# A change to a kernel

A Trainium2 kernel in raw Bass. Each change is traced through the code before it is run; then its result is given, and at the end why.

## The inputs

From the reference program:

~~~python
D_MODEL = 1024
BATCH = 1
SEQ = 256
DEPTH = 2
DEC_BATCH = 8
DEC_SEQ = 4
PAST_LEN = 2048
PAGE_SIZE = 128
N_A_LAYERS = (DEPTH + 1) // 2
N_B_LAYERS = DEPTH // 2
N_VRES = max(N_B_LAYERS - 1, 0)
CHUNK = 128
A_WIDTH = 2 * D_MODEL
A_GROUPS = 8
A_GROUP_DIM = A_WIDTH // A_GROUPS
HEAD_DIM = 64
N_HEADS = D_MODEL // HEAD_DIM
LORA_W = 64
LORA_A = 64
LORA_V = 32
LORA_G = 160
D_FF = 2816
N_EXPERTS = 8
TOP_K = 2
RMS_EPS = 1e-6
LN_EPS = 1e-5
GN_EPS = 64e-5
kernel_name = "gmlp_chunk_rwkv7_hybrid_step"
~~~

The reference program's inputs, by name, type and shape:

~~~text
x_prompt: float32 [1, 256, 1024]
x_sample: float32 [8, 4, 1024]
state_shift: float32 [1, 8, 1024]
state_wkv: float32 [1, 8, 16, 64, 64]
norm_mix_g: float32 [2, 1024]
norm_ffn_g: float32 [2, 1024]
norm_out_g: float32 [1024]
a_w_in: float32 [1, 1024, 4096]
a_b_in: float32 [1, 4096]
a_ln_g: float32 [1, 2048]
a_ln_b: float32 [1, 2048]
a_w_s: float32 [1, 8, 128, 128]
a_b_s: float32 [1, 8, 128]
a_w_out: float32 [1, 2048, 1024]
b_mu: float32 [1, 6, 1024]
b_w_rkv: float32 [1, 3, 1024, 1024]
b_w0: float32 [1, 1024]
b_w1: float32 [1, 1024, 64]
b_w2: float32 [1, 64, 1024]
b_a0: float32 [1, 1024]
b_a1: float32 [1, 1024, 64]
b_a2: float32 [1, 64, 1024]
b_v0: float32 [0, 1024]
b_v1: float32 [0, 1024, 32]
b_v2: float32 [0, 32, 1024]
b_g1: float32 [1, 1024, 160]
b_g2: float32 [1, 160, 1024]
b_k_k: float32 [1, 1024]
b_k_a: float32 [1, 1024]
b_r_k: float32 [1, 16, 64]
b_lnx_g: float32 [1, 1024]
b_lnx_b: float32 [1, 1024]
b_w_out: float32 [1, 1024, 1024]
f_w_gate: float32 [1, 1024, 2816]
f_w_up: float32 [1, 1024, 2816]
f_w_down: float32 [1, 2816, 1024]
m_router: float32 [1, 1024, 8]
m_w_gate: float32 [1, 8, 1024, 2816]
m_w_up: float32 [1, 8, 1024, 2816]
m_w_down: float32 [1, 8, 2816, 1024]
~~~

## The kernel

This version passes the check below. Parts that the changes do not touch are left out, as marked.

~~~python
from contextlib import ExitStack
import concourse.bass as bass
from concourse import mybir
ALU = mybir.AluOpType
ACT = mybir.ActivationFunctionType
AX_X = mybir.AxisListType.X
F32 = mybir.dt.float32
F32R = mybir.dt.float32r
I32 = mybir.dt.int32
U32 = mybir.dt.uint32
P = 128
D, DC = 1024, 8
NP_, NB, NS = 256, 8, 4
SMP = NB * NS
T = NP_ + SMP
# ... lines 16 to 26 left out
SLOT = 2048
RING = 4
MRING = 8
ARENA = 49328
FRING = 3
# ... lines 32 to 34 left out
def trunk_kernel(nc, a, out):
    with ExitStack() as ctx:
        def sb(name, shape, dt=F32):
            return ctx.enter_context(nc.sbuf_tensor(name, shape, dt))
        def sem(name):
            return ctx.enter_context(nc.semaphore(name))
        banks = [ctx.enter_context(nc.psum_tensor(f"bank{i}", [P, 512], F32)) for i in range(8)]
# ... lines 42 to 51 left out
        with nc.sbuf_tensor("arena", [P, ARENA], F32) as arena:
            pass
        with ExitStack() as ff:
            def sbf(name, shape, dt=F32R):
                return ff.enter_context(nc.sbuf_tensor(name, shape, dt))
            fring = sbf("fring", [P, RING, SLOT], F32)
# ... lines 58 to 60 left out
            fw = [(sbf(f"fwH{i}", [P, SLOT]), sbf(f"fwL{i}", [P, SLOT])) for i in range(FRING)]
            sgF = sbf("sgF", [P, 4, T], F32)
            hfF = sbf("hfF", [P, 4, T], F32)
        with ExitStack() as first:
            def sba(name, shape, dt=F32R):
                return first.enter_context(nc.sbuf_tensor(name, shape, dt))
            lowW = [sba(f"lowW{i}", [P, SLOT]) for i in range(RING)]
# ... lines 68 to 72 left out
            bsH, bsL = sba("bsH", [P, G, T]), sba("bsL", [P, G, T])
            sba("skip_b", [P, 19200], F32)
            inW2 = sba("inW2", [P, 1024])
        with ExitStack() as second:
            def sbb(name, shape, dt=F32R):
                return second.enter_context(nc.sbuf_tensor(name, shape, dt))
            sbb("skip_c", [P, RING * SLOT], F32)
            outW0 = sbb("outW0", [P, SLOT])
            sbb("skip_d", [P, 256], F32)
            outW2 = sbb("outW2", [P, SLOT])
            sbb("skip_e", [P, 25216], F32)
            outW1 = sbb("outW1", [P, SLOT])
        with ExitStack() as third:
            third.enter_context(nc.sbuf_tensor("skip_f", [P, 19712], F32))
            vP = third.enter_context(nc.sbuf_tensor("vP", [P, AC, T], F32))
        with ExitStack() as fourth:
            def sbd(name, shape, dt=F32R):
                return fourth.enter_context(nc.sbuf_tensor(name, shape, dt))
            sbd("skip_h", [P, RING * SLOT + 2 * DC * T], F32)
            xvL, xkL, xkH = [sbd(name, [P, DC, T]) for name in ("xvL", "xkL", "xkH")]
# ... lines 93 to 98 stand in the diff
        hH, hL = [sb(name, [P, FC, CAP], F32R) for name in ("hH", "hL")]
        with nc.sbuf_tensor("ytk", [P, 3, 2, D], F32) as ytk:
            pass
        rows2 = sb("xrow", [P, 2, D])
        xrow = rows2[0:CAP]
        xgH, xgL = [sb(name, [P, DC, 2 * CAP], F32R) for name in ("xgH", "xgL")]
        ytk_rest = sb("ytk_rest", [P, 4 * D - 4 * DC * CAP])
        emem = sb("emem", [P, 1024])
        xtk = sb("xtk", [P, 3, D])
        yS = sb("yS", [P, D])
        sgE = sb("sgE", [P, 512])[0:CAP]
        outg = sb("outg", [P, D])
        hS = sb("hS", [P, 2, 512])[0:CAP]
        Sx = sb("Sx", [P, 3, 2 * CAP])
        Dh = nc.dram_tensor("token_rows", (T, D), F32, kind="Internal").ap()
        Dy = nc.dram_tensor("expert_rows", (E_ * CAP + 1, D), F32, kind="Internal").ap()
        def view(off, n, pattern=None, parts=P, mem=None, **kw):
            v = (arena if mem is None else mem)[0:parts, off:off + n]
            return v.rearrange(pattern, **kw) if pattern else v
        def tokens(off, chunks=DC):
            return view(off, chunks * T, "p (c t) -> p c t", c=chunks)
        def slot(i, pattern, parts=P, n=SLOT, off=0, **kw):
            return view(i * SLOT + off, n, pattern, parts=parts, **kw)
        B = [RING * SLOT + DC * T * k for k in range(10)]
# ... lines 123 to 133 left out
            return vec[:, col[name] + c:col[name] + c + 1]
        hT = tokens(B[0])
        uT = tokens(B[3], AC)
        vT = tokens(B[5], AC)
        inW = [x.rearrange("p (k n) -> p k n", k=DC) for x in (*inW01, inW2)]
        outW = [x.rearrange("p (k n) -> p k n", k=AC) for x in (outW1, outW0, outW2)]
        lnG = view(B[7], AW)
        lnB = view(B[7] + AW, AW)
        bsB = tokens(B[9])
        vtok = view(TOK, 3 * AW, "p (i n) -> p i n", i=3)
        xtok = view(TOK + 3 * AW, 3 * D, "p (i n) -> p i n", i=3)
        wsT = view(CHN, G * P, "p (g t) -> p g t", g=G)
        wsraw = view(CHN + G * P, G * P, "p (g t) -> p g t", g=G)
        wsS = view(CHN + 2 * G * P, G * SMP, "p (g t) -> p g t", g=G)
        lnst = view(CHN + 2 * G * P + G * SMP, 3 * 4 * 6, "p (i q s) -> p i q s", i=3, q=4)
        lnmv = view(CHN + 2 * G * P + G * SMP + 72, 6, "p (i s) -> p i s", i=3)
        lnrs = view(CHN + 2 * G * P + G * SMP + 78, 6, "p (i s) -> p i s", i=3)
        xstat = view(CHN + 2 * G * P + G * SMP + 84, 9, "p (k i) -> p k i", k=3)
        xnrow = view(TOK, 3 * D, "p (i n) -> p i n", i=3)
# ... lines 153 to 158 stand in the diff
        wa = slot(WA % RING, "p (k n) -> p k n", n=DC * P, k=DC)
        wa_mu = view(B[8], DC * P, "p (k n) -> p k n", k=DC)
        kkT = tokens(B[1])
        t1T = tokens(B[0])
        rkT = tokens(B[2])
        bonT = tokens(B[3])
        yT = tokens(B[7])
        ysq = view(CHN + 1024, 4 * T, "p (c t) -> p c t", c=4)
        rstd = tokens(B[0])
        KtT, BtT = tokens(B[0]), tokens(B[9])
        tok = view(TOK, 9 * D, "p (m i n) -> p m i n", m=3, i=3)
        Vk, Kk, Bk = tok[:, 0], tok[:, 1], tok[:, 2]
        MS = view(0, RING * SLOT, "p (s i h t) -> p s i h t", s=4, i=2, h=H)
        KL, BL, KA, BA = range(4)
        XT = view(B[0], 2 * D, "p (i h t) -> p i h t", i=2, h=H)
        X = view(B[0] + 2048, D, "p (h t) -> p h t", h=H)
        T1 = view(B[0] + 3072, D, "p (f h t) -> p f h t", f=2, h=8)
        St = view(CHN, 2 * 512, "p (b c i) -> p b c i", b=2, c=DC)
        W1 = view(CHN + 1024, D, "p (x c i) -> p x c i", x=2, c=DC)
# ... lines 178 to 234 left out
        S = {}
        for name in """const pool_order vec_in x_in wsS_in vec_ready tr_ready xt_ready sq_ready
            norm_sum rms_ready rinv_ready h_ready f_hi f_lo f_xh f_xl bias_lo sq_sum gr_ready ws_tr ws_copied ws_masked z_ready gelu_done
            v_tr v_evac v_aggr std_ready v_rstd v_norm mix_ready mix_done ao_ready ffg_ready ffu_ready
            sg_ready hf_ready fd_ready masks end_tr end_rows shift_out xx_ready mx_ready
            lo1_ready lo1_done lo2_ready lo2_done kvr_ready kvr_done kk_raw kk_sq kn_ready kn_root kk_chain
# ... lines 241 to 254 left out
        for n in range(16):
            q = (n + 8) % 16
            piece([(lambda s: slot(s, "p (k n) -> p k n", k=DC), w_in[:, :, 256 * q:256 * q + 256])],
                  "z_ready", 2 * n + 2)
        w_ao = a["a_w_out"][0].rearrange("(k p) n -> p k n", p=P)
        for c in range(DC):
            piece([(lambda s: slot(s, "p (k n) -> p k n", k=AC), w_ao[:, :, P * c:P * c + P])],
# ... lines 262 to 264 left out
        for q in range(11):
            for w, name in ((w_g, "ffg_ready"), (w_u, "ffu_ready")):
                piece([(lambda s: fring[:, s, :].rearrange("p (k n) -> p k n", k=DC), w[:, :, 256 * q:256 * q + 256])],
                      "f_lo", W_LO + 2 * q + (name == "ffu_ready") + 1)
        w_d = a["f_w_down"][0].rearrange("(k p) n -> p k n", p=P)
        for c in range(DC):
            for hf in range(2):
                piece([(lambda s: fring[:, s, 0:11 * P].rearrange("p (k n) -> p k n", k=11),
                        w_d[:, 11 * hf:11 * hf + 11, P * c:P * c + P])], "f_lo", W_LO + 22 + 2 * c + hf + 1)
        piece([(lambda s: slot(s, "p (k n) -> p k n", n=DC * P, k=DC)[:, :, 0:LW], a["b_w1"][0].rearrange("(k p) n -> p k n", p=P)),
               (lambda s: slot(s, "p (k n) -> p k n", n=DC * P, k=DC)[:, :, LW:P], a["b_a1"][0].rearrange("(k p) n -> p k n", p=P))],
              "lo1_ready", 1)
        piece([(lambda s: slot(s, "p (k n) -> p k n", n=DC * LG, k=DC), a["b_g1"][0].rearrange("(k p) n -> p k n", p=P))],
              "lo1_ready", 2)
        piece([(lambda s: slot(s, None, parts=LW, n=D), a["b_w2"][0]),
               (lambda s: slot(s, None, n=D, off=D)[LW:P], a["b_a2"][0])], "lo2_ready", 16)
        for m, i in enumerate((1, 2, 0)):
            w = a["b_w_rkv"][0, i].rearrange("(k p) n -> p k n", p=P)
            for q in range(4):
                piece([(lambda s: slot(s, "p (k n) -> p k n", k=DC), w[:, :, 256 * q:256 * q + 256])],
                      "kvr_ready", 8 * m + 2 * q + 2)
        piece([(lambda s: slot(s, None, n=D), a["b_g2"][0, 0:P]),
               *[(lambda s, q=q: slot(s, None, n=D, off=D)[32 * q:32 * q + 32], a["b_g2"][0, P:LG]) for q in range(4)]],
              "g_ready", DC)
        w = a["b_w_out"][0].rearrange("(k p) n -> p k n", p=P)
        for q in range(4):
            piece([(lambda s: slot(s, "p (k n) -> p k n", k=DC), w[:, :, 256 * q:256 * q + 256])],
# ... lines 292 to 298 left out
        KV, KV_HI, KV_XH, KV_XL = 65, 78, 46, 54
        def f_words(n):
            return SLOT if n < 22 else 11 * P
# ... lines 302 to 434 left out
        def vec_rows(eng, lo, hi):
            at = 0
            for name, n in VEC_ROWS:
# ... lines 438 to 443 left out
                if lo <= at < hi:
                    eng.dma_start(vecrows[at % P:at % P + n, at // P, :], flat).then_inc(S["vec2_in" if lo else "vec_in"], 16)
                at += n
        block = ctx.enter_context(nc.Block())
        @block.sync
        def _(sp):
# ... lines 450 to 452 left out
            def stream(lo, hi):
                for n in range(lo, hi):
# ... lines 455 to 544 left out
        def _(pool):
# ... lines 546 to 596 left out
                                         pattern=[[1, width]], channel_multiplier=-1))
            step(g.tensor_scalar(mskS[SB], mskS[0:SMP], -1.0, None, ALU.mult))
            step(g.tensor_tensor(msk, mskW[:, :, 0:64], mskW[:, :, 64:128], ALU.add))
            step(g.tensor_tensor(lvl, lvlW[:, :, :, 0:64], lvlW[:, :, :, 64:128], ALU.add))
            step(g.tensor_tensor(id64, ident[:, 0:64], ident[:, 64:128], ALU.add))
            bm = bmask[0:SMP]
            step(g.memset(bm, 1.0))
            step(g.affine_select(out=bm, in_=bm, compare_op=ALU.is_ge, fill=0.0, base=0,
                                 pattern=[[-NS, NB]], channel_multiplier=1))
            step(g.affine_select(out=bm, in_=bm, compare_op=ALU.is_ge, fill=0.0, base=NS - 1,
                                 pattern=[[NS, NB]], channel_multiplier=-1))
            step(g.tensor_copy(bmask[SB], bm))
            step(g.memset(segm, 1.0))
            step(g.memset(segm[:, 0:NP_].rearrange("p (n s) -> p n s", s=CH)[:, :, 0:1], 0.0))
            g.memset(segm[:, NP_:T].rearrange("p (n s) -> p n s", s=NS)[:, :, 0:1], 0.0).then_inc(S["masks"], 1)
            norm_add(1, tokens(B[2]))
            norm_add(2, tokens(B[7]))
            pool.wait_ge(landed[WA % RING], arrival[WA])
            mu_wa = vec[:, col["b_mu"] + 24:col["b_mu"] + 40].rearrange("p (i k) -> p k i", i=2)
# ... lines 616 to 621 stand in the diff
            pool.wait_ge(S["rb_ready"], DC)
            g.tensor_copy(XT, bc(id64, 1, [P, 2 * H, 64]).rearrange("p (i h) t -> p i h t", i=2)).then_inc(S["masks"], 1)
            pool.wait_ge(S["masks"], 3)
            g.tensor_copy(XTq[SB], bc(id64[SB, SMP:2 * SMP], 1, [SMP, H, SMP])).then_inc(S["masks"], 1)
            def key_blocks(p):
                kk = Kk[0:2 * SMP, 2, P * p:P * p + P].rearrange("p (x j) -> p x j", x=2)
                g.tensor_tensor(KBx[:, p % 2], bc(kk, 2, [2 * SMP, 2, NB, HD]),
                                bc(bmask.unsqueeze(1), 3, [2 * SMP, 2, NB, HD]), ALU.mult).then_inc(S["q_pool"], 1)
                q_wait(pool, "q_kb", p)
            pool.wait_ge(S["masks"], 4)
            pool.wait_ge(S["bon_ready"], DC)
            for c in range(DC):
                g.tensor_scalar(bonT[:, c, :], bonT[:, c, :], vcol("b_lnx_b", c), None, ALU.add).then_inc(S["gn_add"], 1)
            pool.wait_ge(S["gn_add"], DC)
            pool.wait_ge(S["sc_ready"], 16)
            key_blocks(0)
            key_blocks(1)
            for st in steps:
                if st[0] == "q_qs":
# ... lines 641 to 715 left out
        def _(act):
# ... lines 717 to 730 left out
            def a_raw(n):
                return slot((n // 2) % RING, "p (k n) -> p k n", k=DC)[:, :, P * (n % 2):P * (n % 2) + P]
            def a_w_high(n):
# ... lines 734 to 737 left out
                nc.scalar.activation(inW[n % 3], a_raw(n), ACT.Copy).then_inc(S["f_hi"], 1)
            def o_w_high(c):
# ... lines 740 to 746 left out
                nc.scalar.activation(outW[c % 3], slot(c % RING, "p (k n) -> p k n", k=AC), ACT.Copy) \
                    .then_inc(S["f_hi"], 1)
            nc.scalar.activation(onesR[:, :], ones[:, :], ACT.Copy)
            a_w_high(0)
            a_w_high(1)
            for c in range(DC):
                act.wait_ge(S["tr_ready"], c + 2)
                nc.scalar.activation(inH[:, c, :], banks[c][:, 0:T], ACT.Copy, scale=vcol("norm_mix_g", c)) \
                    .then_inc(S["h_ready"], 1)
            a_w_high(2)
            for g_ in range(32):
# ... lines 758 to 760 left out
                if g_ == 28:
                    act.wait_ge(S["v_norm"], 3)
                    nc.scalar.activation(bsH[:, :, :], bsB, ACT.Copy).then_inc(S["std_ready"], 1)
# ... lines 764 to 774 left out
            def f_w_high(n):
# ... lines 776 to 784 left out
                nc.scalar.activation(fw[n % FRING][0][:, 0:w], fring[:, (F_GU + n) % RING, 0:w], ACT.Copy) \
                    .then_inc(S["f_hi"], 1)
            o_w_high(1)
            for c in range(AC):
# ... lines 789 to 791 left out
                nc.scalar.activation(vH[:, c, :], vP[:, c, :], ACT.Copy).then_inc(S["f_xh"], 1)
            for c in range(DC):
# ... lines 794 to 796 left out
                nc.scalar.activation(fxH[:, c, :], xT[:, c, :], ACT.Copy, scale=vcol("norm_ffn_g", c)) \
                    .then_inc(S["f_xh"], 1)
# ... lines 799 to 801 left out
            for n in range(FPIECES):
# ... lines 803 to 806 left out
                if n == 0:
                    norm_root(1)
                if n and n % 2 == 0 and n <= 22:
                    for j in range(2):
                        m = n - 2 + j
                        act.wait_ge(S["hf_ready"], m + 1)
                        nc.scalar.activation(fhH[:, m, :], hfF[:, m % 4, :], ACT.Copy).then_inc(S["f_xh"], 1)
                if n % 2 == 1 and n < 22:
                    for j in range(2):
                        m = n - 1 + j
                        act.wait_ge(S["gr_ready"], m + 1)
                        nc.scalar.activation(sgF[:, m % 4, :], sgF[:, m % 4, :], ACT.Silu).then_inc(S["sg_ready"], 1)
            norm_act(2, tokens(B[7]))
            s_ = nc.scalar
            s_.preload_act_table_set("sigmoid_and_others")
            for hf in range(2):
                act.wait_ge(S["end_tr"], hf + 1)
                s_.activation(shrow[:, 512 * hf:512 * hf + 512], banks[4 + hf][0:1 + NB, :], ACT.Copy) \
                    .then_inc(S["end_rows"], 1)
            def kv_w_high(j):
# ... lines 827 to 833 stand in the diff
                    s_.activation((xkH, xvH)[m][:, c, :], (m1T, m0T)[m][:, c, :], ACT.Copy).then_inc(S["f_xh"], 1)
            kv_w_high(0)
            act.wait_ge(S["masks"], 1)
            act.wait_ge(S["lo1_ready"], 1)
            s_.activation(lw1, banks[0][0:LW, 0:T], ACT.Tanh).then_inc(S["lo1_done"], 1)
            s_.activation(la1, banks[0][LW:P, 0:T], ACT.Copy).then_inc(S["lo1_done"], 1)
            kv_x_high(0)
            act.wait_ge(S["lo1_ready"], 2)
            s_.activation(lg1[:, 0, :], banks[2][:, 0:T], ACT.Sigmoid).then_inc(S["lo1_done"], 1)
            s_.activation(lg1[:, 1, :], banks[3][:, 0:T], ACT.Copy).then_inc(S["lo1_done"], 1)
            def decay_rate(n):
                act.wait_ge(S["lo2_ready"], n + 1)
                dst, name = (aT, "b_a0") if n % 2 else (dT, "b_w0")
                s_.activation(dst[:, n // 2, :], banks[4 + n % 4][:, 0:T], ACT.Sigmoid, bias=vcol(name, n // 2)) \
                    .then_inc(S["lo2_done"], 1)
            for m in range(4):
                decay_rate(m)
            kv_w_high(1)
            for n in range(16):
                act.wait_ge(S["kvr_ready"], n + 1)
                dst = (kT[:, n % 8, :], vfT[:, n % 8, :])[n // 8]
                s_.activation(dst, banks[n % 4][:, 0:T], ACT.Copy).then_inc(S["kvr_done"], 1)
                if n < 3:
                    for m in range(4 * n + 4, 4 * n + 8):
                        decay_rate(m)
                if n == 0:
                    act.wait_ge(S["lo1_ready"], 3)
                    s_.activation(lg1[:, 1, :], banks[3][:, 0:T], ACT.Sigmoid).then_inc(S["lo1_done"], 1)
                    kv_w_high(2)
                if n == 1:
# ... lines 864 to 875 stand in the diff
            act.wait_ge(S["kn_root"], DC + 1)
# ... lines 877 to 882 stand in the diff
            s_.activation(t1T, t1T, ACT.Exp, scale=DECAY).then_inc(S["exp_ready"], 1)
            for n in range(18):
                act.wait_ge(S["tk_tr"], n + 1)
                m, i, q = n // 6, n % 6 // 2, n % 2
                rows = TILES[i][1]
                dst = Kk[SB, 2] if (m, i) == (1, 2) else tok[0:rows, (0, 2, 1)[m], i]
                s_.activation(dst[:, 512 * q:512 * q + 512], banks[4 + n % 2][0:rows, :], ACT.Copy).then_inc(S["tk_act"], 1)
            for st in steps:
                k = st[0]
                if k == "x0":
                    i = st[1]
                    for x in range(2):
                        for f in range(2):
                            act.wait_ge(S["xt_tr"], 2 * i + f + 1)
                            dst = XT[:, i, 8 * f:8 * f + 8, :] if x else X[:, 8 * f:8 * f + 8, :]
                            s_.activation(dst, banks[1 + 3 * f + x][:, :].rearrange("p (h t) -> p h t", h=8), ACT.Copy) \
                                .then_inc(S["x0_ready"], 1)
                elif k == "t1":
                    _, i, m = st
                    n = 5 * i + m - 1
                    for f in range(2):
                        act.wait_ge(S["t1_ready"], 2 * n + f + 1)
                        s_.activation(T1[:, f], banks[3 * f][:, :].rearrange("p (h t) -> p h t", h=8), ACT.Copy) \
                            .then_inc(S["t1_done"], 1)
                elif k == "w1":
                    c, tb = st[1], 64 * (1 - st[1] % 2)
                    act.wait_ge(S["w1_ready"], c + 1)
                    s_.activation(W1[tb:tb + 64, 0], banks[0][tb:tb + 64, :].rearrange("p (c i) -> p c i", c=DC), ACT.Copy) \
                        .then_inc(S["w1_act"], 1)
                elif k == "u":
                    c, tb = st[1], 64 * (st[1] % 2)
                    act.wait_ge(S["u_ready"], 2 * c + 1)
                    s_.activation(Us[tb:tb + 64, 0], banks[2][tb:tb + 64, :].rearrange("p (c i) -> p c i", c=DC), ACT.Copy) \
                        .then_inc(S["u_act"], 1)
                elif k == "y":
                    c = st[1]
                    act.wait_ge(S["y_ready"], c + 1)
                    s_.activation(yT[:, :, CH * c:CH * c + CH], banks[5][:, :].rearrange("p (c t) -> p c t", c=DC), ACT.Copy) \
                        .then_inc(S["y_done"], 1)
                elif k == "q_x0":
                    g_ = st[1]
                    q_wait(act, "q_x0", g_)
                    s_.activation(Xq[SB, 8 * g_:8 * g_ + 8, :], banks[7][SB, 0:256].rearrange("p (h t) -> p h t", h=8), ACT.Copy) \
                        .then_inc(S["q_act"], 1)
                elif k == "q_t1":
                    g_ = st[1]
                    q_wait(act, "q_t1", g_)
                    s_.activation(T1q[SB, 8 * g_:8 * g_ + 8, :], banks[7][SB, 0:256].rearrange("p (h t) -> p h t", h=8), ACT.Copy) \
                        .then_inc(S["q_act"], 1)
                elif k == "q_s0":
                    p = st[1]
                    q_wait(act, "q_s0", p)
                    s_.activation(S0[p], banks[6][:, :].rearrange("p (b i) -> p b i", b=NB), ACT.Copy) \
                        .then_inc(S["q_act"], 1)
                elif k == "q_qs" and st[1] % 4 == 3:
# ... lines 938 to 940 left out
                    s_.activation(Qs, banks[6][:, 0:256].rearrange("p (q r t) -> p q r t", q=4, r=2), ACT.Copy) \
                        .then_inc(S["q_act"], 1)
                elif k == "q_w1":
                    q_wait(act, "q_w1", st[1])
                    s_.activation(W1q[SB], banks[7][SB, :], ACT.Copy).then_inc(S["q_act"], 1)
                elif k == "q_u":
                    g_ = st[1]
                    q_wait(act, "q_u", g_)
                    s_.activation(Vk[SB, 2, 512 * g_:512 * g_ + 512], banks[7][SB, :], ACT.Copy).then_inc(S["q_act"], 1)
                elif k == "q_st":
                    p = st[1]
                    q_wait(act, "q_st", p)
                    s_.activation(nat[p], banks[6 if p in (0, 1, 2, 4, 6) else 7][:, :].rearrange("p (q h j) -> p q h j", q=NB // 2, h=2),
                                  ACT.Copy).then_inc(S["q_act"], 1)
# ... lines 955 to 965 left out
                elif k == "state":
                    act.wait_ge(S["end_tr"], 3)
                    s_.activation(wkvo, banks[6][:, :].rearrange("p (c j) -> p c j", c=DC), ACT.Copy).then_inc(S["end_rows"], 1)
# ... lines 969 to 974 left out
            def e_w_high(rd, g):
# ... lines 976 to 978 left out
                s_.activation(wH[:, hslot(g), :], ering[:, eslot(g), :], ACT.Copy).then_inc(S["e_hi"], 1)
            def e_x_high(rd, e):
                for j in range(2):
                    act.wait_ge(S["e_xtr"], rd * 2 * E_ + (2 * e + j + 1))
                    s_.activation(xgH[:, 4 * j:4 * j + 4, CAP * (e % 2):CAP * (e % 2) + CAP],
                                  banks[2 + j][:, 0:4 * CAP].rearrange("p (c s) -> p c s", c=4),
                                  ACT.Copy).then_inc(S["e_xga"], 1)
            def e_result(rd, e):
# ... lines 987 to 991 left out
                s_.activation(yS[0:CAP, 0:512], banks[4][0:CAP, :], ACT.Copy).then_inc(S["e_ya"], 1)
            def row_evict(n):
# ... lines 994 to 996 left out
                s_.activation(xtk[0:rows, i, 512 * q:512 * q + 512], banks[ROWS_AT[n]][0:rows, :], ACT.Copy) \
# ... lines 998 to 1010 left out
            for rows, lo, hi in ((P, 0, 2), (SMP, 2, 3)):
                s_.activation(lnT[0:rows, lo:hi], banks[2][0:rows, lo:hi], ACT.Ln, bias=eps[0:rows, 0:1],
                              scale=1.0 / D).then_inc(S["rms_ready"], 1)
            act.wait_ge(S["rms_ready"], 4)
            for rows, lo, hi in ((P, 0, 2), (SMP, 2, 3)):
                s_.activation(rinvT[0:rows, lo:hi], lnT[0:rows, lo:hi], ACT.Exp, scale=-0.5).then_inc(S["rinv_ready"], 1)
# ... lines 1017 to 1025 left out
            def e_round(rd):
# ... lines 1027 to 1030 left out
                for g in range(ALL):
# ... lines 1032 to 1041 left out
                    if i in HID_AT:
# ... lines 1043 to 1045 left out
                        s_.activation(hH[:, 4 * q:4 * q + nb, :], banks[6 + q % 2][:, 0:nb * CAP]
                                      .rearrange("p (j s) -> p j s", j=nb), ACT.Copy).then_inc(S["e_hh"], 1)
                    if i == 27 and e < E_ - 1:
                        e_x_high(rd, e + 1)
                    if main(rd) and e == LAST and i == 10:
                        act.wait_ge(S["last_sx"], 4)
                        s_.activation(SwT, banks[2][0:CAP, 0:T], ACT.Copy).then_inc(S["last_sx"], 1)
# ... lines 1053 to 1060 left out
            def last_evict():
                act.wait_ge(S["last_sx"], 6)
                s_.activation(yS[0:CAP, 0:512], banks[4][0:CAP, :], ACT.Copy).then_inc(S["e_ya"], 1)
                act.wait_ge(S["e_piece"], ALL)
                s_.activation(yS[0:CAP, 512:1024], banks[5][0:CAP, :], ACT.Copy).then_inc(S["e_yd"], 1)
# ... lines 1066 to 1077 left out
            with act.Else():
                act.wait_ge(S["last_sx"], 6)
                s_.activation(yS[0:CAP, 0:512], banks[4][0:CAP, :], ACT.Copy).then_inc(S["e_ya"], 1)
                s_.activation(w7[:, 2, 0:1], eps[:, 0:1], ACT.Sqrt)
                for i, (_, n) in enumerate(TILES):
# ... lines 1083 to 1085 left out
                    if i == 0:
                        act.wait_ge(S["e_piece"], ALL)
                        s_.activation(yS[0:CAP, 512:1024], banks[5][0:CAP, :], ACT.Copy).then_inc(S["e_yd"], 1)
# ... lines 1089 to 1096 left out
                for i in (1, 2):
# ... lines 1098 to 1100 left out
                    s_.activation(ytk[0:n, i, 0, 0:512], ytk[0:n, i, 0, 0:512], ACT.Copy, scale=ost[0:n, 2, i:i + 1]) \
                        .then_inc(S["h_act"], 1)
        @block.vector
        def _(dve):
# ... lines 1105 to 1127 left out
            def a_w_low(n):
                dve.wait_ge(S["f_hi"], n + 1)
                raw = slot((n // 2) % RING, "p (k n) -> p k n", k=DC)[:, :, P * (n % 2):P * (n % 2) + P]
                low = lowW[(n // 2) % RING].rearrange("p (k n) -> p k n", k=DC)[:, :, P * (n % 2):P * (n % 2) + P]
                v.tensor_tensor(low, raw, inW[n % 3].bitcast(F32), ALU.subtract).then_inc(S["f_lo"], 1)
            def o_w_low(c):
                dve.wait_ge(S["f_hi"], 32 + c + 1)
                raw = slot(c % RING, "p (k n) -> p k n", k=AC)
                low = lowW[c % RING].rearrange("p (k n) -> p k n", k=AC)
                v.tensor_tensor(low, raw, outW[c % 3].bitcast(F32), ALU.subtract).then_inc(S["f_lo"], 1)
# ... lines 1138 to 1143 left out
            def v_scale(i):
                n = TILES[i][1]
                dve.wait_ge(S["rows_in"], 64)
                v.scalar_tensor_tensor(out=vtok[0:n, i, :], in0=vtok[0:n, i, :], scalar=lnmv[0:n, i, 0:1],
                                       in1=lnG[0:n, :], op0=ALU.subtract, op1=ALU.mult).then_inc(S["v_rstd"], 1)
# ... lines 1149 to 1156 left out
            for c in range(DC):
                dve.wait_ge(S["h_ready"], c + 1)
                v.scalar_tensor_tensor(out=inL[:, c, :], in0=banks[c][:, 0:T], scalar=vcol("norm_mix_g", c), in1=inH[:, c, :].bitcast(F32),
                                       op0=ALU.mult, op1=ALU.subtract).then_inc(S["f_xl"], 1)
# ... lines 1161 to 1197 left out
            v.tensor_tensor(bsL[:, :, :], bsB, bsH[:, :, :].bitcast(F32), ALU.subtract).then_inc(S["bias_lo"], 1)
            o_w_low(0)
            dve.wait_ge(S["gelu_done"], 32)
            for c in range(AC + 1):
# ... lines 1202 to 1206 left out
                if c:
                    dve.wait_ge(S["f_xh"], c)
                    v.tensor_tensor(vL[:, c - 1, :], vP[:, c - 1, :], vH[:, c - 1, :].bitcast(F32), ALU.subtract).then_inc(S["f_xl"], 1)
            def f_w_low(n):
                dve.wait_ge(S["f_hi"], W_LO + n + 1)
                w = f_words(n)
                v.tensor_tensor(fw[n % FRING][1][:, 0:w], fring[:, (F_GU + n) % RING, 0:w],
                                fw[n % FRING][0][:, 0:w].bitcast(F32), ALU.subtract).then_inc(S["f_lo"], 1)
            def f_x_low(c):
                dve.wait_ge(S["f_xh"], X_HI + c + 1)
                v.scalar_tensor_tensor(out=fxL[:, c, :], in0=xT[:, c, :], scalar=vcol("norm_ffn_g", c),
                                       in1=fxH[:, c, :].bitcast(F32), op0=ALU.mult, op1=ALU.subtract).then_inc(S["f_xl"], 1)
# ... lines 1219 to 1233 left out
            for n in range(FPIECES):
# ... lines 1235 to 1243 left out
                if n and n % 2 == 0 and n <= 22:
                    for j in range(2):
# ... lines 1246 to 1248 left out
                        if m >= 4:
                            dve.wait_ge(S["f_xl"], X_LO + DC + m - 3)
                        v.tensor_tensor(hfF[:, m % 4, :], banks[2 + j][:, 0:T], sgF[:, m % 4, :], ALU.mult) \
                            .then_inc(S["hf_ready"], 1)
                    for j in range(2):
                        m = n - 2 + j
                        dve.wait_ge(S["f_xh"], X_HI + DC + m + 1)
                        v.tensor_tensor(fhL[:, m, :], hfF[:, m % 4, :], fhH[:, m, :].bitcast(F32), ALU.subtract) \
                            .then_inc(S["f_xl"], 1)
# ... lines 1258 to 1269 left out
            v.tensor_tensor(xxT[:, :, 1:NP_], hT[:, :, 0:NP_ - 1], hT[:, :, 1:NP_], ALU.subtract).then_inc(S["xx_ready"], 1)
            v.tensor_scalar(xxT[:, :, 0:1], hT[:, :, 0:1], -1.0, None, ALU.mult).then_inc(S["xx_ready"], 1)
            v.tensor_tensor(xs[:, :, :, 1:NS], hs[:, :, :, 0:NS - 1], hs[:, :, :, 1:NS], ALU.subtract) \
                .then_inc(S["xx_ready"], 1)
            shift = vec[:, col["state_shift"]:col["state_shift"] + 64].rearrange("p (b c) -> p c b", c=DC)
            v.tensor_tensor(xs[:, :, :, 0], shift, hs[:, :, :, 0], ALU.subtract).then_inc(S["xx_ready"], 1)
            dve.wait_ge(S["xx_ready"], 6)
            def mix(n, i):
                for c in range(DC):
                    v.scalar_tensor_tensor(out=mixbuf[n % 2][:, c, :], in0=xxT[:, c, :], scalar=vcol("b_mu", 8 * i + c),
                                           in1=hT[:, c, :], op0=ALU.mult, op1=ALU.add).then_inc(S["mx_ready"], 1)
            def kv_w_low(j):
                dve.wait_ge(S["f_hi"], KV_HI + j + 1)
                v.tensor_tensor(lowW[(KV + j) % RING][:, :], slot((KV + j) % RING, None), kvW[j % 3][:, :].bitcast(F32),
                                ALU.subtract).then_inc(S["f_lo"], 1)
            def kv_x_low(m):
                raw, high, low = ((m1T, xkH, xkL), (m0T, xvH, xvL))[m]
                for c in range(DC):
                    dve.wait_ge(S["f_xh"], KV_XH + DC * m + c + 1)
                    v.tensor_tensor(low[:, c, :], raw[:, c, :], high[:, c, :].bitcast(F32), ALU.subtract) \
                        .then_inc(S["f_xl"], 1)
# ... lines 1291 to 1301 left out
            dve.wait_ge(S["kvr_ready"], 8)
# ... lines 1303 to 1308 left out
            dve.wait_ge(S["mx_ready"], 32)
# ... lines 1310 to 1321 left out
            v.tensor_tensor(dT, t1T, dT, ALU.subtract).then_inc(S["scan_ready"], 1)
# ... lines 1323 to 1330 left out
            def at_ends(src, dst, ends):
                for lo, hi, s0, n, w in ((0, NP_, 0, 4, CH), (NP_, T, 4, NB, NS)):
                    v.tensor_tensor(dst[:, :, lo:hi].rearrange("p c (n s) -> p c n s", n=n),
                                    src[:, :, lo:hi].rearrange("p c (n s) -> p c n s", n=n),
# ... lines 1335 to 1343 left out
            dve.wait_ge(S["kvr_ready"], 16)
# ... lines 1345 to 1352 left out
            def r_chunks(lo, hi):
                for c in range(lo, hi):
                    dve.wait_ge(S["kvr_ready"], 16 + c + 1)
# ... lines 1356 to 1454 left out
            def e_w_low(rd, g):
                dve.wait_ge(S["e_hi"], rd * ALL + (g + 1))
                v.tensor_tensor(wL[:, hslot(g), :], ering[:, eslot(g), :], wH[:, hslot(g), :].bitcast(F32),
                                ALU.subtract).then_inc(S["e_lo"], 1)
# ... lines 1459 to 1492 left out
            for i, (_, n) in enumerate(TILES):
                v.tensor_tensor(wts[0:n, i, 0:1], top[0:n, i, 1:2], top[0:n, i, 0:1], ALU.subtract).then_inc(S["r_sel"], 1)
# ... lines 1495 to 1522 left out
            def e_x_low(rd, e):
                for j in range(2):
                    dve.wait_ge(S["e_xga"], rd * 2 * E_ + (2 * e + j + 1))
                    o = CAP * (e % 2)
                    v.tensor_tensor(xgL[:, 4 * j:4 * j + 4, o:o + CAP],
                                    banks[2 + j][:, 0:4 * CAP].rearrange("p (c s) -> p c s", c=4),
                                    xgH[:, 4 * j:4 * j + 4, o:o + CAP].bitcast(F32), ALU.subtract).then_inc(S["e_xgd"], 1)
# ... lines 1530 to 1619 left out
            def e_round(rd):
# ... lines 1621 to 1627 left out
                for g in range(ALL):
# ... lines 1629 to 1646 left out
                    if i in HID_AT:
# ... lines 1648 to 1650 left out
                        v.tensor_tensor(hL[:, 4 * q:4 * q + nb, :], banks[6 + q % 2][:, 0:nb * CAP]
                                        .rearrange("p (j s) -> p j s", j=nb), hH[:, 4 * q:4 * q + nb, :].bitcast(F32),
                                        ALU.subtract).then_inc(S["e_hl"], 1)
# ... lines 1654 to 1670 left out
            assert chain[0] == r_first
# ... lines 1672 to 1688 left out
            with dve.Else():
# ... lines 1690 to 1697 left out
                for i, (_, n) in enumerate(TILES):
                    dve.wait_ge(S["o_std"], 3 + 2 * i + 2)
                    link(v.reciprocal(ost[0:n, 2, i:i + 1], ost[0:n, 1, i:i + 1]))
                    lo = 512 if i else 0
                    dve.wait_ge(S["c_add"], 9 + i + 1)
                    v.scalar_tensor_tensor(out=ytk[0:n, i, 0, lo:D], in0=xtk[0:n, i, lo:D], scalar=ost[0:n, 2, i:i + 1],
                                           in1=outg[0:n, lo:D], op0=ALU.mult, op1=ALU.mult).then_inc(S["h_dve"], 1)
        @block.tensor
        def _(pe):
# ... lines 1707 to 1718 left out
            n_piece = [0]
            def arrived():
                n = n_piece[0]
                n_piece[0] += 1
                pe.wait_ge(landed[n % RING], arrival[n])
                return n % RING
# ... lines 1725 to 1733 left out
            def f_product(bank, w2, x2, k, start, stop):
                for m, (l, r) in enumerate(((0, 0), (1, 0), (0, 1))):
                    mm = t.matmul(bank[:, 0:T], w2[l], x2[r][:, k, :], start=(start and m == 0), stop=(stop and m == 2))
                return mm
            for n in range(16):
                w = lowW[n % RING].rearrange("p (k n) -> p k n", k=DC)
                n_piece[0] += 1
                for j in range(2):
                    g_ = 2 * n + j
                    pe.wait_ge(S["f_lo"], g_ + 1)
                    if g_ >= 4:
                        pe.wait_ge(S["gelu_done"], g_ - 3)
                    for k in range(DC):
                        if g_ == 0:
                            pe.wait_ge(S["f_xl"], k + 1)
                        mm = f_product(banks[g_ % 4], (inW[g_ % 3][:, k, :], w[:, k, P * j:P * j + P]), (inH, inL), k,
# ... lines 1750 to 1791 left out
            for c in range(DC):
                w = lowW[c % RING].rearrange("p (k n) -> p k n", k=AC)
                n_piece[0] += 1
                pe.wait_ge(S["f_lo"], 32 + c + 1)
                if c >= 4:
                    pe.wait_ge(S["xt_ready"], DC + c - 3)
                for k in range(AC):
                    if c == 0:
                        pe.wait_ge(S["f_xl"], DC + k + 1)
                    mm = f_product(banks[c % 4], (outW[c % 3][:, k, :], w[:, k, :]), (vH, vL), k,
                                   k == 0, k == AC - 1)
                mm.then_inc(S["ao_ready"], 1)
            for n in range(22):
                q, up = n // 2, n % 2
                n_piece[0] += 1
                pe.wait_ge(S["f_lo"], W_LO + n + 1)
                w2 = [x[:, :].rearrange("p (k n) -> p k n", k=DC) for x in fw[n % FRING]]
                for j in range(2):
# ... lines 1810 to 1813 left out
                    for k in range(DC):
                        if n == 0 and j == 0:
                            pe.wait_ge(S["f_xl"], X_LO + k + 1)
                        mm = f_product(banks[2 * up + j], [x[:, k, P * j:P * j + P] for x in w2], (fxH, fxL), k,
# ... lines 1818 to 1821 left out
            for n in range(22, FPIECES):
                c, hf = (n - 22) // 2, n % 2
                n_piece[0] += 1
# ... lines 1825 to 1830 left out
                pe.wait_ge(S["f_lo"], W_LO + n + 1)
                w2 = [x[:, 0:11 * P].rearrange("p (k n) -> p k n", k=11) for x in fw[n % FRING]]
                for k in range(11):
                    if c == 0:
                        pe.wait_ge(S["f_xl"], X_LO + DC + 11 * hf + k + 1)
                    mm = f_product(banks[c % 4], [x[:, k, :] for x in w2], (fhH, fhL), 11 * hf + k,
# ... lines 1837 to 1839 left out
            n_piece[0] += 1
            assert n_piece[0] == WA + 1
# ... lines 1842 to 1851 left out
            def project(bank, w, x, ks, inc, first_wait=None):
                for k in range(ks):
                    if first_wait is not None:
                        pe.wait_ge(S["mx_ready"], first_wait + k + 1)
                    mm = t.matmul(bank, w(k), x[:, k, :], start=(k == 0), stop=(k == ks - 1))
                if inc:
                    mm.then_inc(S[inc], 1)
# ... lines 1859 to 1863 left out
            s_ = arrived()
            g1v = slot(s_, "p (k n) -> p k n", n=DC * LG, k=DC)
            project(banks[2][:, 0:T], lambda k: g1v[:, k, 0:P], m0T, DC, None, 0)
# ... lines 1867 to 1871 left out
            s_ = arrived()
            w2v = (slot(s_, None, parts=LW, n=D), slot(s_, None, n=D, off=D)[LW:P])
            pe.wait_ge(S["end_rows"], 2)
            pe.wait_ge(S["lo1_done"], 2)
            def decay_rate(c):
                for half in range(2):
                    n = 2 * c + half
                    if n >= 4:
                        pe.wait_ge(S["lo2_done"], n - 3)
                    t.matmul(banks[4 + n % 4][:, 0:T], w2v[half][:, P * c:P * c + P], (lw1, la1)[half],
# ... lines 1882 to 1888 left out
                t.matmul(banks[BON[c]][:, 0:T], halves[:, :], rkT[:, c, :], start=True, stop=True) \
                    .then_inc(S["rb_ready"], 1)
            def to_tokens(m):
                if m == 0:
                    pe.wait_ge(S["kvr_done"], 16)
                    pe.wait_ge(S["kn_root"], DC)
                else:
                    pe.wait_ge(S["scaled"], (4, 7)[m - 1])
                src = (vfT, BtT, KtT)[m]
                for n in range(6 * m, 6 * m + 6):
                    i, q = n % 6 // 2, n % 2
                    if n >= 2:
                        pe.wait_ge(S["tk_act"], n - 1)
                    t0, rows = TILES[i]
                    for j in range(4):
                        mm = t.transpose(banks[4 + n % 2][0:rows, P * j:P * j + P], src[:, 4 * q + j, t0:t0 + rows],
                                         ident[:, :])
                    mm.then_inc(S["tk_tr"], 1)
            decay_rate(0)
# ... lines 1908 to 1920 stand in the diff
                    elif n >= 4:
                        pe.wait_ge(S["kvr_done"], n + j - 3)
# ... lines 1923 to 1937 stand in the diff
                    if n + j == 0:
                        pe.wait_ge(S["lo1_done"], 4)
                        pe.wait_ge(S["xx_ready"], 7)
                        t.matmul(banks[3][:, 0:T], fold.rearrange("p b m -> p (b m)"), lg1[:, 1, :], start=True, stop=True) \
                            .then_inc(S["lo1_ready"], 1)
                if n == 14:
                    for c in range(DC):
                        pe.wait_ge(S["kk_sq"], c + 1)
                        if c == 0:
                            pe.wait_ge(S["lo2_done"], 16)
                        elif c >= 4:
                            pe.wait_ge(S["kn_root"], c - 3)
                        t.matmul(banks[4 + c % 4][:, 0:T], halves[:, :], kkT[:, c, :], start=True, stop=True) \
                            .then_inc(S["kn_ready"], 1)
                if 18 <= n < 22:
                    to_tokens(n // 2 - 9)
                if n == 20:
                    bonus(0)
                    bonus(1)
# ... lines 1957 to 1973 left out
            for st in steps:
# ... lines 1975 to 2252 left out
                elif k == "gate":
                    c = st[1]
                    if c == 0:
                        s_ = arrived()
                        g2v = (slot(s_, None, n=D), slot(s_, None, n=D, off=D))
# ... lines 2258 to 2270 left out
                elif k == "wo":
                    k_ = st[1]
                    if k_ == 0:
                        wo = [slot(arrived(), "p (k n) -> p k n", k=DC) for q in range(2)]
# ... lines 2275 to 2297 left out
            for q in range(2, 4):
                w = slot(arrived(), "p (k n) -> p k n", k=DC)
# ... lines 2300 to 2375 left out
            def down(g, k, hf):
                i = g % EPIECES
                r = i - 22
                w2 = [x[:, hslot(g), :].rearrange("p (k n) -> p k n", k=2) for x in (wH, wL)]
                return product(banks[4 + hf][0:CAP, :], [x[:, 2 * r + k, :] for x in (hH, hL)],
                               [x[:, k, 512 * hf:512 * hf + 512] for x in w2],
# ... lines 2382 to 2399 left out
            def e_round(rd):
# ... lines 2401 to 2403 left out
                for g in range(ALL):
# ... lines 2405 to 2418 left out
                    if i < 22:
                        kn, half = (4, i % 2) if i < 20 else (DC, 0)
                        b, w = ((i % 4) // 2, 512) if i < 20 else (i - 20, 256)
                        w2 = [x[:, hslot(g), :].rearrange("p (k n) -> p k n", k=kn) for x in (wH, wL)]
                        for k in range(kn):
                            kk = kn * half + k
                            mm = product(banks[b][0:CAP, 0:w], [x[:, kk, o:o + CAP] for x in (xgH, xgL)],
                                         [x[:, k, :] for x in w2], kk == 0, kk == DC - 1)
# ... lines 2427 to 2475 left out
~~~

## The check

Each version is built for the chip and then run in the instruction-level simulator with its race detector on. The run must end, and the outputs must be finite and agree with the reference within bounds. A version can fail by a data race, a semaphore race, a deadlock, NaN or inf, wrong values, a read of memory that it has not written, or a refusal by the build. The simulator fills memory that was never written with NaN and refuses most reads of bytes that still belong to an earlier tile.

## Change 1, to the kernel above

~~~diff
--- before.py
+++ after.py
@@ -93,6 +93,13 @@
             sbd("skip_i", [P, 5 * DC * T], F32)
             kvW = [sbd(f"kvW{i}", [P, SLOT]) for i in range(3)]
             xvH = sbd("xvH", [P, DC, T])
+            sbd("skip_j", [P, 768 + 1152], F32)
+            xrH = sbd("xrH", [P, 6, T])
+        with ExitStack() as fifth:
+            fifth.enter_context(nc.sbuf_tensor("skip_k", [P, RING * SLOT + 10 * DC * T + 3072], F32))
+            xrHrest = fifth.enter_context(nc.sbuf_tensor("xrHrest", [P, 2, T], F32R))
+            fifth.enter_context(nc.sbuf_tensor("skip_l", [P, 3072 - 2 * T], F32))
+            rW = fifth.enter_context(nc.sbuf_tensor("rW", [P, SLOT], F32R))
         ering = sb("ering", [P, MRING, SLOT])
         wH = sb("wH", [P, HRING, SLOT], F32R)
         wL = sb("wL", [P, HRING, SLOT], F32R)
@@ -153,6 +160,8 @@
         xsq = view(TOK + 3 * D, 3 * D, "p (i n) -> p i n", i=3)
         xxT, m0T, m1T = tokens(B[1]), tokens(B[2]), tokens(B[3])
         mixbuf = (m0T, m1T)
+        xr_high = [xrH[:, c, :] for c in range(6)] + [xrHrest[:, c, :] for c in range(2)]
+        high_w = [kvW[j % 3] for j in range(10)] + [rW, kvW[2]]
         QR = view(B[4], 2 * DC * T, "p (c r t) -> p c r t", c=DC, r=2)
         kT, vfT, aT, dT = tokens(B[6]), tokens(B[7]), tokens(B[8]), tokens(B[9])
         WA = 62
@@ -616,6 +625,18 @@
             pool.wait_ge(S["ffu_ready"], FC)
             g.tensor_tensor(wa_mu.rearrange("p k (i n) -> p k i n", i=2), wa.rearrange("p k (i n) -> p k i n", i=2),
                             bc(mu_wa, 3, [P, DC, 2, LW]), ALU.mult).then_inc(S["masks"], 1)
+            pool.wait_ge(S["f_lo"], KV_HI + 8)
+            pool.wait_ge(S["f_xl"], KV_XL + 2 * DC)
+            def r_w_low(j):
+                pool.wait_ge(S["f_hi"], KV_HI + j + 1)
+                g.tensor_tensor(lowW[(KV + j) % RING][:, :], slot((KV + j) % RING, None), high_w[j][:, :].bitcast(F32),
+                                ALU.subtract).then_inc(S["f_lo"], 1)
+            r_w_low(8)
+            for c in range(DC):
+                pool.wait_ge(S["f_xh"], KV_XH + 2 * DC + c + 1)
+                g.tensor_tensor(xkL[:, c, :], m1T[:, c, :], xr_high[c].bitcast(F32), ALU.subtract).then_inc(S["f_xl"], 1)
+            for j in range(9, 12):
+                r_w_low(j)
             pool.wait_ge(S["shift_out"], 32)
             pool.wait_ge(S["tk_act"], 18)
             pool.wait_ge(S["r_done"], DC)
@@ -827,7 +848,11 @@
                 act.wait_ge(landed[(KV + j) % RING], arrival[KV + j])
                 if j >= 3:
                     act.wait_ge(S["kvr_ready"], 2 * j - 4)
-                s_.activation(kvW[j % 3][:, :], slot((KV + j) % RING, None), ACT.Copy).then_inc(S["f_hi"], 1)
+                s_.activation(high_w[j][:, :], slot((KV + j) % RING, None), ACT.Copy).then_inc(S["f_hi"], 1)
+            def r_x_high(lo, hi):
+                for c in range(lo, hi):
+                    act.wait_ge(S["mx_ready"], DC * 3 + c + 1)
+                    s_.activation(xr_high[c], m1T[:, c, :], ACT.Copy).then_inc(S["f_xh"], 1)
             def kv_x_high(m):
                 for c in range(DC):
                     act.wait_ge(S["mx_ready"], DC * (m + 1) + c + 1)
@@ -864,12 +889,16 @@
                     kv_x_high(1)
                 if n == 3:
                     kv_w_high(3)
-                if n in (3, 5, 7, 9):
+                if n in (3, 5, 7, 9, 11, 13):
                     kv_w_high((n + 5) // 2)
+                if n == 12:
+                    r_x_high(0, 6)
                 if n == 8:
                     for c in range(DC):
                         act.wait_ge(S["kk_raw"], c + 1)
                         s_.activation(kkT[:, c, :], QR[:, c, 0, :], ACT.Square).then_inc(S["kk_sq"], 1)
+            r_x_high(6, DC)
+            kv_w_high(10)
             s_.preload_act_table_set("natural_log_exp_and_others")
             act.wait_ge(S["kn_root"], DC)
             s_.activation(kkT, kkT, ACT.Ln).then_inc(S["kn_root"], 1)
@@ -877,6 +906,7 @@
             s_.activation(kkT, kkT, ACT.Exp, scale=-0.5).then_inc(S["kn_root"], 1)
             act.wait_ge(S["scan_ready"], DC + 1)
             s_.activation(dT, dT, ACT.Exp, scale=-DECAY).then_inc(S["exp_ready"], 1)
+            kv_w_high(11)
             act.wait_ge(S["kk_chain"], DC + 2)
             s_.activation(kkT, t1T, ACT.Exp, scale=-DECAY).then_inc(S["exp_ready"], 1)
             act.wait_ge(S["exp_ready"], 2)
@@ -1908,13 +1938,10 @@
             decay_rate(1)
             for n in range(0, 24, 2):
                 piece_no = n // 2
-                if n < 16:
-                    assert n_piece[0] == KV + piece_no
-                    n_piece[0] += 1
-                    pe.wait_ge(S["f_lo"], KV_HI + piece_no + 1)
-                    w2 = [x[:, :].rearrange("p (k n) -> p k n", k=DC) for x in (kvW[piece_no % 3], lowW[(KV + piece_no) % RING])]
-                else:
-                    w = slot(arrived(), "p (k n) -> p k n", k=DC)
+                assert n_piece[0] == KV + piece_no
+                n_piece[0] += 1
+                pe.wait_ge(S["f_lo"], KV_HI + piece_no + 1)
+                w2 = [x[:, :].rearrange("p (k n) -> p k n", k=DC) for x in (high_w[piece_no], lowW[(KV + piece_no) % RING])]
                 for j in range(2):
                     if n >= 20:
                         pe.wait_ge(S["r_done"], n + j - 19)
@@ -1923,15 +1950,15 @@
                     elif n == 2:
                         pe.wait_ge(S["lo1_done"], 5)
                     m = n // 8
-                    if m < 2:
-                        for k in range(DC):
-                            if n % 8 == 0 and j == 0:
-                                pe.wait_ge(S["f_xl"], KV_XL + DC * m + k + 1)
-                            mm = f_product(banks[(n + j) % 4], [x[:, k, P * j:P * j + P] for x in w2],
-                                           ((xkH, xkL), (xvH, xvL))[m], k, k == 0, k == DC - 1)
-                        mm.then_inc(S["kvr_ready"], 1)
-                    else:
-                        project(banks[(n + j) % 4][:, 0:T], lambda k: w[:, k, P * j:P * j + P], m1T, DC, "kvr_ready", 24)
+                    for k in range(DC):
+                        if n % 8 == 0 and j == 0:
+                            pe.wait_ge(S["f_xl"], KV_XL + DC * m + k + 1)
+                        x2 = (xkH[:, k, :], xkL[:, k, :]) if m == 0 else (xvH[:, k, :], xvL[:, k, :]) if m == 1 else \
+                            (xr_high[k], xkL[:, k, :])
+                        for half, (l, r) in enumerate(((0, 0), (1, 0), (0, 1))):
+                            mm = t.matmul(banks[(n + j) % 4][:, 0:T], w2[l][:, k, P * j:P * j + P], x2[r],
+                                          start=(k == 0 and half == 0), stop=(k == DC - 1 and half == 2))
+                    mm.then_inc(S["kvr_ready"], 1)
                     if n + j < 3:
                         decay_rate(2 * (n + j) + 2)
                         decay_rate(2 * (n + j) + 3)
~~~

### Trace

1. Hunks in order.
 - Allocations: `xrH` [P,6,T] behind `skip_j`; a fifth stack with `xrHrest` [P,2,T] and `rW` [P,SLOT], aliasing the arena.
 - `xr_high` lists eight chunk views; `high_w` maps piece j to `kvW[j % 3]` for j<10, `rW` for 10, `kvW[2]` for 11.
 - Pool: waits on `f_lo` and `f_xl`, then `r_w_low(8..11)` into `lowW` and eight subtracts into `xkL`.
 - ACT: `kv_w_high` writes `high_w[j]`; new `r_x_high`.
 - ACT loop: pieces 8 and 9 at n=11 and 13, `r_x_high(0, 6)` at n=12, then `r_x_high(6, DC)` and `kv_w_high(10)`.
 - ACT: `kv_w_high(11)` between two Exp activations.
 - PE: pieces 8..11 wait on `f_lo` instead of `arrived()`, and use three products per k with `xr_high` and `xkL`.

2. Addresses in 4-byte words from the arena base. T=288, DC*T=2304, RING*SLOT=8192, so B[k]=8192+2304k and the end of B[9] is 31232. The fourth stack gives `xvL` at 12800 (B[2]), `xkL` at 15104 (B[3]), `xkH` at 17408 (B[4]); after `skip_i` at 19712..31232 come `kvW0` 31232..33280, `kvW1` 33280..35328, `kvW2` 35328..37376, `xvH` 37376..39680. `skip_j` runs to 41600, `xrH` is 41600..43328. In the fifth stack `xrHrest` is 34304..34880 and `rW` is 37376..39424. All end inside 49328.

3. Is `xrHrest`, inside `kvW1`, written too early? `kvW1` serves pieces 1, 4 and 7 only, since 10 uses `rW`. `r_x_high(6, DC)` follows the ACT loop whose n=15 trip has `act.wait_ge(S["kvr_ready"], n + 1)`, i.e. 16. Piece 7 makes increments 15 and 16, and its matmuls waited on the low part. Closed.

4. Is `rW` over `xvH` safe? `kv_w_high(10)` waits `2 * j - 4` = 16, so every v product is finished. Its low subtraction was waited on by PE through `f_xl`. Closed.

5. Rotation of the others: j=8 waits 12 (piece 5, the previous `kvW2` user, done), j=9 waits 14 (piece 6 done, `kvW0`), j=11 waits 18 (piece 8 done, `kvW2`). Each prior reader is closed by its count.

6. `xkL` shares the words of `m1T`. The Pool subtract reads `m1T[:, c, :]` and writes the same words, elementwise in place. It waits `f_xh` KV_XH+16+c+1, which follows the ACT copy of chunk c, itself gated on `mx_ready` 24+c+1. The former k-time `xkL` was read by products up to `kvr_ready` 8, and DVE has `dve.wait_ge(S["kvr_ready"], 8)` there; the mix statement after it is left out.

7. Semaphore mixing: Pool now increments `f_lo` and `f_xl`, formerly DVE's in this stretch. The Pool waits `f_lo` KV_HI+8 and `f_xl` KV_XL+16 come before its own increments, so all DVE kv increments precede them. Each Pool increment then comes in Pool order with PE thresholds KV_HI+9..12. Pool subtracts touch only SBUF, so GpSimd is legal. The Trainium skill's GPSIMD engine page says consecutive Pool instructions are no barrier between cores, but none of these subtracts touches words that another of them writes.

8. Could ACT block? `kv_w_high(11)` needs `kvr_ready` 18, i.e. n=16,17 on PE. Those need `f_lo` KV_HI+9 (ACT piece 8 at n=11, then Pool) and `f_xl` (ACT `r_x_high`, both parts issued before). They need no later Exp from the printed lines. Closed.

9. Which other views cover `kvW2` and `rW` during the r products? `tok = view(TOK, 9 * D, ...)` splits into `Vk`, `Kk`, `Bk` of 3072 words each. The TOK line is left out; the new constant `RING * SLOT + 10 * DC * T + 3072` and the split `768 + 1152` match TOK=31232 and an end of 40448. Then `Vk` is 31232..34304, `Kk` 34304..37376, `Bk` 37376..40448.

10. PE trips: n=18 runs piece 9, then `to_tokens(n // 2 - 9)` = `to_tokens(0)`; n=20 runs piece 10, then `to_tokens(1)`; n=22 runs piece 11 after that. For m=0 ACT writes `Vk`, over `kvW0` (piece 9) and the front of `kvW1`. ACT waits `tk_tr`, incremented by transposes issued after piece 9's matmuls. The TensorE page states that matmuls start and complete in program order, so piece 9 is finished. Closed. For m=1, i=0,1, ACT writes `Bk`, over `rW` (piece 10); the same order closes it.

11. What does m=1, i=2 write? `dst = Kk[SB, 2] if (m, i) == (1, 2) else ...`. For n=10 and 11: `Kk[:, 2]` is 34304+2048 = 36352..37376, on the SB partitions. That is columns 1024..2047 of `kvW2`, the weights of k=4..7 of the piece it holds.

12. Which piece holds `kvW2` then? ACT order is `kv_w_high(11)`, the remaining Exps, then the tk loop. So `kvW2` contains piece 11's high part, and ACT writes tokens over it at tk trips 10 and 11 once `tk_tr` reaches 11 and 12. Those increments come from `to_tokens(1)`, issued by PE before the n=22 matmuls.

13. Does anything hold either side? The ACT copy waits only `act.wait_ge(S["tk_tr"], n + 1)`. PE at n=22 waits `f_lo` KV_HI+12 and `r_done` 3 and 4. Its last transpose group, n=11, waits `tk_act` 10, meaning trips 0..9; trips 10 and 11 are not covered. No printed wait at n=22 asks for `tk_act`, and none makes ACT await `kvr_ready` 24. The PE read of `high_w[11][:, 4..7, ...]` and the ACT write to `Kk[SB, 2]` are therefore unordered. Even an ordering by unseen lines of `bonus` could only put the write first and corrupt weights.

14. Pool's `r_w_low(11)` reads the same words under `f_hi`; the ACT tk copies do not wait for its `f_lo` either, a second unordered pair. Before the change r pieces used the raw slots, so `kvW2` was dead after piece 5.

15. `xrHrest` at 34304..34880 lies in `Kk[:, 0]`, which is filled only for m=2, not in the n=18 and n=20 calls. That place is no trouble within the printed loop.

16. Weighing: the rotation, in-place subtraction and counters hold. Piece 11 in `kvW2` beneath the early `Kk[SB, 2]` copies has no order; the detector should report this on any schedule, ahead of wrong r values. Forecast: a data race on SBUF between ACT and PE (or Pool).

Verdict before the run: it fails with a data race (chance of passing: 4 in 100).

### Result

The version failed with a data race.

~~~text
RaceCondition: Single-core race (core 0)
WRITE(arena) without proper synchronization with prior op READ(kvW2) which is Pool instruction #113, but this WRITE is only synchronized with Pool instructions through #112.
Prior Instruction I-2223 :  PL TensorTensor wait:S[f_hi]>=90 out=[dt.float32r@lowW0_set:[[2048, 128], [1, 2048]]] in=[dt.float32@arena_set:[[49328, 128], [1, 2048]], dt.float32@kvW2_set:[[2048, 128], [1, 2048]]] op=AluOpType.subtract  update:S[f_lo]++1
Current Instruction I-3257 : ACT Activation wait:S[tk_tr]>=11 out=[dt.float32@arena_set+1614848:[[49328, 32], [1, 512]]] in=[dt.float32@bank4_set:[[512, 32], [1, 512]], 0, 1, 0] func=ActivationFunctionType.Copy  update:S[tk_act]++1
~~~

## Trying a fix

Steps 11 to 14 found this. Prior I-2223 is `r_w_low(11)` reading `kvW2` (step 14's pair); current I-3257 waits `tk_tr` 11, so it is tk trip 10. A repair can hold trips 10 and 11 until Pool and TensorE have finished with piece 11.

~~~diff
--- before.py
+++ after.py
@@ -916,4 +916,6 @@
                 m, i, q = n // 6, n % 6 // 2, n % 2
                 rows = TILES[i][1]
+                if n == 10:
+                    act.wait_ge(S["kvr_ready"], 24)
                 dst = Kk[SB, 2] if (m, i) == (1, 2) else tok[0:rows, (0, 2, 1)[m], i]
                 s_.activation(dst[:, 512 * q:512 * q + 512], banks[4 + n % 2][0:rows, :], ACT.Copy).then_inc(S["tk_act"], 1)
~~~

`kvr_ready` 24 comes after the last product of piece 11, and TensorE waited `f_lo` KV_HI+12 before it, so both readers are closed. Transposes 10 and 11 need `tk_act` only 9 and 10, so the printed lines form no cycle. The risk is a left-out wait in `bonus`, or on the way to `r_done` 4, that asks for `tk_act` 11 or more and would deadlock. A second race under the moved operands is also possible. Passing is likelier than not. Chance of passing: 77 in 100.

The patched version passed the check.

The pass confirms that holding tk trips 10 and 11 for `kvr_ready` 24 leaves no reported race, and that no left-out wait turns the hold into a deadlock; the patched version was not run on a chip. The patch cures the fault and keeps the change. It gives up the overlap of trips 10 and 11 with piece 11's products. Issuing `to_tokens(1)` after those products is another place to mend, untested.

## Why change 1 failed

The deciding rule is the code's: an engine's write to aliased words needs a wait that comes after every reader of them on another engine, and `tk_tr` 11 and 12 are raised by transposes that TensorE issues before piece 11's products. TensorE waits for the Pool subtract (`f_lo` KV_HI+12) only at those products, so these counts cover neither the Pool read that the message names nor the matmul reads. Before the change piece 5 was the last user of `kvW2`, finished at `kvr_ready` 12, and the r products read the raw slots.

The Trainium skill's architecture page calls unsynchronised access by independent engines a real hazard, so a chip could compute wrong r values; not run.

The trace in hindsight. Steps 11 to 14 hold and decided it. Step 13 put PE first, while the message names the Pool read of step 14; both follow from the same placement. Step 9 inferred the left-out TOK as 31232, which the message's offset confirms. Step 6 left the DVE mix order behind unprinted lines; the patched version passes without touching `xkL` or `m1T`.

To carry over. When a new weight piece reuses an aliased buffer, work out which words later token copies write, including the irregular `Kk[SB, 2]` destination, and check that some wait ahead of them is met only after every reader of the new piece, the Pool subtract as well as the matmuls.
